# Transformer block: two feed-forward layers, two token mixers, memory attention

A Trainium2 kernel in Tile, and a series of changes to it. Each change is traced through the code, then its result is given.

The kernel runs one block over 256 tokens in two halves of 128 partitions, with the residual kept in `xs`. Weights and most activations are split into F32R `hi` and `lo` parts, and each product of split operands is three TensorE matmuls accumulated in PSUM. ScalarE and VectorE move the sums out, apply activations, softmax and gains, and `rstd_of` turns sums of squares into an inverse root mean square. Tiles come from tagged pools with a fixed number of slots, and reads and writes of tiles order the engines. `issue_after` and `after` add order within one engine's queue.

## The inputs

The reference program's inputs, by name, type and shape:

~~~text
x: float32 [1, 256, 1024]
mem: float32 [1, 256, 1024]
ffn1_pre_g: float32 [1, 1024]
ffn1_w_in: float32 [1, 1024, 5632]
ffn1_w_down: float32 [1, 2816, 1024]
ffn1_post_g: float32 [1, 1024]
mix_pre_g: float32 [1, 1024]
w_in: float32 [1, 1024, 9224]
hg_lb_logits: float32 [2, 8, 128]
hg_norm_g: float32 [1, 1024]
fox_f_bias: float32 [1, 8]
w_branch_a: float32 [1, 1024, 1024]
w_branch_b: float32 [1, 1024, 1024]
b_gate: float32 [1, 2048]
w_out: float32 [1, 1024, 1024]
mix_post_g: float32 [1, 1024]
mem_pre_g: float32 [1, 1024]
mem_kv_g: float32 [1, 1024]
w_mq: float32 [1, 1024, 1024]
w_mkv: float32 [1, 1024, 2048]
w_mo: float32 [1, 1024, 1024]
mem_post_g: float32 [1, 1024]
ffn2_pre_g: float32 [1, 1024]
ffn2_w_in: float32 [1, 1024, 5632]
ffn2_w_down: float32 [1, 2816, 1024]
ffn2_post_g: float32 [1, 1024]
~~~

## The kernel

This version passes the check below.

~~~python
import math
from contextlib import ExitStack, contextmanager
import concourse.bass as bass
import concourse.tile as tile
from concourse import mybir
from concourse.masks import make_identity
from concourse._compat import with_exitstack
F32 = mybir.dt.float32
F32R = mybir.dt.float32r
I32 = mybir.dt.int32
AF = mybir.ActivationFunctionType
ALU = mybir.AluOpType
AX = mybir.AxisListType
P = 128
D = 1024
T = 256
KB = D // P
D_FF = 2816
FC = 256
GF = 344
NFF = D_FF // FC
EPS = 1e-6
BIG = 1e30
LEVELS = (0, 1, 2, 4, 8, 16, 32)
STAG = 3
L_ACT = 21
L_F1 = 24
L_IA = 36
L_WO = 28
L_MK = 108
L_MO = 21
L_F2 = 44
L_OA = 20
F_T = (8, 26)
F_O = (27, 42)
L_Y = 16
M_O = (24, 36)
R_AT = (18, 52, 86, 120, 160, 206, 252, 298, 344)
WARM = 8
X_AT = 11
_ORDER = [
    ("f1_in", 4 * NFF), ("f1_dn", 2 * NFF),
    ("q_a", 8), ("f_a", 8), ("i_a", 8), ("q_b", 8), ("k_b", 8), ("v_b", 8),
    ("gates", 16), ("br_a", 8), ("br_b", 8), ("w_out", 8),
    ("mk", 8), ("mv", 8), ("mq", 8), ("mo", 8),
    ("f2_in", 4 * NFF), ("f2_dn", 2 * NFF),
]
_AT = {}
_n = 0
for _name, _cnt in _ORDER:
    _AT[_name] = _n
    _n += _cnt
N_UNITS = _n
@with_exitstack
def block_kernel(ctx: ExitStack, tc: tile.TileContext, wts, head_in, gf_in, x_in, mem_in, memT_in, cols, rows, fbias, masks, out):
    nc = tc.nc
    V, S, G, PE = nc.vector, nc.scalar, nc.gpsimd, nc.tensor
    cp = ctx.enter_context(tc.tile_pool(name="consts", bufs=1))
    wp = ctx.enter_context(tc.tile_pool(name="weights", bufs=4))
    mp = ctx.enter_context(tc.tile_pool(name="data", bufs=21))
    sp = ctx.enter_context(tc.tile_pool(name="small", bufs=8))
    dp = ctx.enter_context(tc.tile_pool(name="dram", bufs=1, space=bass.MemoryType.DRAM))
    pp = ctx.enter_context(tc.tile_pool(name="psum", bufs=2, space=bass.MemoryType.PSUM))
    log = []
    def MM(*args, **kw):
        log.append(PE.matmul(*args, **kw).ins)
    @contextmanager
    def after(i):
        with tc.high_priority(), tc.issue_after(log[min(i, len(log) - 1)]):
            yield
    count = [0]
    def nm(s):
        count[0] += 1
        return f"{s}_{count[0]}"
    def m4(shape, dt=F32, n="m"):
        return mp.tile(shape, dt, tag="m4", name=nm(n))
    def s1(n=1, dt=F32, name="s"):
        return sp.tile([P, n], dt, tag=f"s{n}", name=nm(name), bufs=16)
    def acc():
        return pp.tile([P, 512], F32, tag="acc", name=nm("acc"), bufs=4)
    def mm():
        return pp.tile([P, 512], F32, tag="mm", name=nm("mm"), bufs=2)
    def trp():
        return pp.tile([P, 512], F32, tag="tr", name=nm("tr"), bufs=2)
    cache = {}
    loads = []
    def parts_of():
        return [wp.tile([P, D], F32R, tag=t, name=nm(t), bufs=8) for t in ("hi", "lo")]
    def load_split(src, n=512):
        raw = wp.tile([P, D], F32, tag="raw", name=nm("raw"), bufs=4)
        hi, lo = parts_of()
        r, h, l = raw, hi, lo
        if n < 512:
            r, h, l = (p.rearrange("p (k n) -> p k n", k=2)[:, :, :n] for p in (raw, hi, lo))
        loads.append(nc.sync.dma_start(r, src).ins)
        S.copy(h, r)
        V.tensor_tensor(out=l, in0=r, in1=h.bitcast(F32), op=ALU.subtract)
        return hi, lo
    def unit(name, i):
        u = _AT[name] + i
        if u not in cache:
            cache[u] = load_split(wts[u - 4])
        return cache[u]
    def chunk(name, c):
        return [unit(name, 4 * c + i) for i in range(4)]
    def blk(units, kb, n=512):
        hi, lo = units[kb // 2]
        o = (kb % 2) * 512
        return hi[:, o : o + n], lo[:, o : o + n]
    def split(hi, lo, src):
        S.copy(hi, src)
        V.tensor_tensor(out=lo, in0=src, in1=hi.bitcast(F32), op=ALU.subtract)
    class Pair:
        def __init__(self, n=2):
            self.h, self.l = [], []
            for _ in range(n):
                self.more()
        def more(self):
            self.h.append(m4([P, 4, T], F32R, "hT"))
            self.l.append(m4([P, 4, T], F32R, "lT"))
        def hi(self, kb, a=0, b=T):
            return self.h[kb // 4][:, kb % 4, a:b]
        def lo(self, kb, a=0, b=T):
            return self.l[kb // 4][:, kb % 4, a:b]
    def proj_tok(ps, X, units, h, n=512):
        a, b = h * P, h * P + P
        for kb in range(KB):
            wh, wl = blk(units, kb, n)
            MM(ps, X.hi(kb, a, b), wh, start=(kb == 0), stop=False)
            MM(ps, X.hi(kb, a, b), wl, start=False, stop=False)
            MM(ps, X.lo(kb, a, b), wh, start=False, stop=(kb == KB - 1))
    def proj_col(ps, X, units, cb):
        a, b = cb * P, cb * P + P
        for kb in range(KB):
            wh, wl = blk(units, kb)
            MM(ps, wh[:, a:b], X.hi(kb), start=(kb == 0), stop=False)
            MM(ps, wh[:, a:b], X.lo(kb), start=False, stop=False)
            MM(ps, wl[:, a:b], X.hi(kb), start=False, stop=(kb == KB - 1))
    def proj_col2(X, units, cbs):
        ps = mm()
        for j, cb in enumerate(cbs):
            proj_col(ps[:, j * T : (j + 1) * T], X, units, cb)
        return ps.rearrange("p (c t) -> p c t", c=2)
    def bc(a, shape, dim):
        return a.unsqueeze(dim).to_broadcast(shape)
    ones = cp.tile([P, P], F32, name="ones")
    V.memset(ones, 1.0)
    ident = cp.tile([P, P], F32, name="ident")
    make_identity(nc, ident)
    warm = s1(name="warm")
    mhalf = cp.tile([P, 1], F32, name="mhalf")
    G.memset(mhalf, -0.5)
    xs = cp.tile([P, 2, D], F32, name="xs")
    cols_s = cp.tile([P, 64], F32, name="cols_s")
    fb_s = cp.tile([8, 1], F32, name="fb_s")
    masks_s = cp.tile([P, len(LEVELS), 64], I32, name="masks_s")
    junk = cp.tile([P, 512], F32, name="junk")
    G_F1, G_MIX, G_MEM, G_KV, G_F2, G_HG, C_LB = 0, 8, 16, 24, 32, 40, 48
    def rstd_of(s, factor=1.0):
        v = s1(name="v")
        G.tensor_scalar(out=v, in0=s[:, 0:1], scalar1=s[:, 1:2], scalar2=EPS / factor**2, op0=ALU.add, op1=ALU.add)
        r = s1(name="rstd")
        G.tensor_tensor(out=r, in0=v, in1=mhalf, op=ALU.pow)
        return r
    def ssq(dst, src, factor=1.0):
        S.activation(junk[:, : src.shape[-1]], src, AF.Square, scale=1.0 / (factor * math.sqrt(D)), accum_out=dst)
    def rstd_x(src):
        s = s1(2, name="ss2")
        for j in range(2):
            ssq(s[:, j : j + 1], src[j])
        return rstd_of(s)
    def x_halves(h):
        return [xs[:, h, 0:512], xs[:, h, 512:]]
    def row_of(r2):
        ps = trp()
        for h in range(2):
            dg = sp.tile([P, P], F32, tag="diag", name=nm("diag"), bufs=2)
            V.tensor_scalar(out=dg, in0=ident, scalar1=r2[h], scalar2=None, op0=ALU.mult)
            MM(ps[:, h * P : (h + 1) * P], ones, dg, start=True, stop=True)
        row = sp.tile([P, T], F32, tag="row", name=nm("row"), bufs=2)
        S.copy(row, ps[:, :T])
        return row
    def gain_split(X, kb, src, g, a=0, b=T, first=False):
        gs = cols_s[:, g + kb : g + kb + 1] if isinstance(g, int) else g
        if first:
            V.tensor_scalar(out=X.hi(kb, a, b), in0=src, scalar1=gs, scalar2=None, op0=ALU.mult)
        else:
            S.activation(X.hi(kb, a, b), src, AF.Copy, scale=gs)
        V.scalar_tensor_tensor(out=X.lo(kb, a, b), in0=src, scalar=gs, in1=X.hi(kb, a, b).bitcast(F32), op0=ALU.mult, op1=ALU.subtract)
    def to_T(X, src, h, g, qs=(0, 1)):
        for q in qs:
            ps = trp()
            for j in range(4):
                kb = 4 * q + j
                PE.transpose(ps[:, j * P : (j + 1) * P], src(kb), ident)
            for j in range(4):
                gain_split(X, 4 * q + j, ps[:, j * P : (j + 1) * P], g, h * P, h * P + P)
    def x_blocks(h):
        return lambda kb: xs[:, h, kb * P : (kb + 1) * P]
    def score_psum():
        return [p[:, a * T : (a + 1) * T] for p in (acc(), acc()) for a in range(2)]
    def load_row(i):
        r = m4([P, D], n="grow")
        nc.sync.dma_start(r, rows[i].partition_broadcast(P))
        return r
    def post(ps, h, grow, factor=1.0, store=False):
        s = s1(2, name="ss2")
        ts = []
        for j in range(2):
            ssq(s[:, j : j + 1], ps[j], factor)
            t = sp.tile([P, 512], F32, tag="z2", name=nm("post"), bufs=3)
            V.tensor_tensor(out=t, in0=ps[j], in1=grow[:, j * 512 : (j + 1) * 512], op=ALU.mult)
            ts.append(t)
        r = rstd_of(s, factor)
        for j, (t, xh) in enumerate(zip(ts, x_halves(h))):
            V.scalar_tensor_tensor(out=xh, in0=t, scalar=r, in1=xh, op0=ALU.mult, op1=ALU.add)
            if store:
                nc.sync.dma_start(out[h * P : (h + 1) * P, j * 512 : (j + 1) * 512], xh)
    def post_last(ps, h, grow, factor):
        s = s1(2, name="ss2")
        ts = []
        for j in range(2):
            ssq(s[:, j : j + 1], ps[j], factor)
            t = sp.tile([P, 512], F32, tag="z2", name=nm("post"), bufs=3)
            V.tensor_tensor(out=t, in0=ps[j], in1=grow[:, j * 512 : (j + 1) * 512], op=ALU.mult)
            ts.append(t)
        r = rstd_of(s, factor)
        for eng, a, b, queue in ((G, 512, 768, nc.scalar), (V, 0, 512, nc.sync), (V, 768, 1024, nc.sync)):
            xh = xs[:, h, a:b]
            t = ts[a // 512][:, a % 512 : a % 512 + b - a]
            if eng is G:
                S.activation(t, t, AF.Copy, scale=r)
                G.tensor_tensor(out=xh, in0=t, in1=xh, op=ALU.add)
            else:
                V.scalar_tensor_tensor(out=xh, in0=t, scalar=r, in1=xh, op0=ALU.mult, op1=ALU.add)
            queue.dma_start(out[h * P : (h + 1) * P, a:b], xh)
    def ffn(w_in, w_dn, X, r2, n_tok, i_row, first_half, second_half=None):
        acts = {}
        late = []
        ats = {}
        def flush(n):
            if late:
                c = late.pop(0)
                tr = trp()
                trv = tr.rearrange("p (j t) -> p j t", j=2)
                with after(n):
                    for h in range(2):
                        for j in range(2):
                            PE.transpose(trv[:, j, h * P : (h + 1) * P], ats[c, h][:, j * P : (j + 1) * P], ident)
                    split(acts[c][:, 0], acts[c][:, 1], trv)
        def act_evac(ps, c, h):
            sg = sp.tile([P, FC], F32, tag="c1", name=nm("sg"), bufs=7)
            S.activation(sg, ps[:, :FC], AF.Silu, scale=r2[h])
            a = sp.tile([P, FC], F32, tag="c1", name=nm("at"), bufs=7)
            V.scalar_tensor_tensor(out=a, in0=ps[:, FC:], scalar=r2[h], in1=sg, op0=ALU.mult, op1=ALU.mult)
            ats[c, h] = a
            if h == 1:
                late.append(c)
        def act_tok(c, h):
            ps = mm()
            proj_tok(ps, X, chunk(w_in, c), h)
            act_evac(ps, c, h)
        def act_first(c, bank):
            u = chunk(w_in, c)
            outs = [bank(), bank()]
            for kb in range(KB):
                wh, wl = blk(u, kb)
                for i in range(3):
                    for h in range(2):
                        a, b = h * P, h * P + P
                        x, w = ((X.hi(kb, a, b), wh), (X.lo(kb, a, b), wh), (X.hi(kb, a, b), wl))[i]
                        MM(outs[h], x, w, start=(kb == 0 and i == 0), stop=(kb == KB - 1 and i == 2))
            return outs
        def down(c, h, cols=((0, 512), (512, 1024))):
            act = acts[c]
            hs = slice(h * P, (h + 1) * P)
            for j in range(2):
                wh, wl = unit(w_dn, 2 * c + j)
                ah, al = act[:, 0, j, hs], act[:, 1, j, hs]
                for lo, up in cols:
                    for i, (a, w) in enumerate(((ah, wh), (ah, wl), (al, wh))):
                        MM(accs[h][lo // 512][:, lo % 512 : lo % 512 + up - lo], a, w[:, lo:up], start=(c == 0 and j == 0 and i == 0), stop=(c == NFF - 1 and j == 1 and i == 2))
        for c in range(n_tok):
            acts[c] = m4([P, 2, 2, T], F32R, "act")
        for h in range(2):
            m = len(log)
            for c in range(n_tok):
                act_tok(c, h)
            if h == 0 and n_tok:
                second_half(m)
        accs = None
        done = 0
        if callable(r2):
            outs = [act_first(c, acc) for c in range(2)]
            r2 = r2()
            for c in range(2):
                acts[c] = m4([P, 2, 2, T], F32R, "act")
                for h in range(2):
                    act_evac(outs[c][h], c, h)
            n_tok = 2
        for c in range(n_tok, NFF):
            acts[c] = m4([P, 2, 2, T], F32R, "act")
            if c == 2 and first_half:
                n = len(log)
                outs = act_first(c, mm)
                for h in range(2):
                    flush(n + L_ACT + 24 * h)
                    act_evac(outs[h], c, h)
            else:
                for h in range(2):
                    n = len(log)
                    act_tok(c, h)
                    if c == 2 or c > NFF - STAG + 1:
                        flush(n + L_ACT)
            if c == 6:
                grow = load_row(i_row)
                if first_half:
                    with tc.issue_after(loads[-1]):
                        nc.sync.dma_start(masks_s, masks)
            if accs is None:
                accs = [[acc(), acc()], [acc(), acc()]]
            while done < min(c - 1, NFF - STAG):
                n = len(log)
                for h in range(2):
                    down(done, h)
                flush(n + L_ACT)
                done += 1
        left, right = (0, 512), (512, 1024)
        m = len(log)
        for cut in (left, right):
            for c in range(NFF - STAG, NFF):
                down(c, 0, (cut,))
        flush(m + L_ACT)
        post(accs[0], 0, grow, 0.5, not first_half)
        m = len(log)
        if first_half:
            for c in range(NFF - STAG, NFF):
                down(c, 1)
            first_half(m)
            post(accs[1], 1, grow, 0.5)
        else:
            for cut in (left, right):
                for c in range(NFF - STAG, NFF):
                    down(c, 1, (cut,))
            post_last(accs[1], 1, grow, 0.5)
    X1 = Pair()
    heads = [wp.tile([P, D], F32, tag="raw" if kb < 4 else "extra", name=nm("head"), bufs=4) for kb in range(KB)]
    for kb in range(KB):
        loads.append(nc.sync.dma_start(heads[kb][:, : T + 512 + KB], head_in[kb]).ins)
    warm_last = S.activation(warm, ones[:, 0:1], AF.Silu).ins
    wps = trp()
    for _ in range(WARM):
        MM(wps[:, :P], ones, ones, start=True, stop=True)
    lo_last = warm_last
    for kb in range(KB):
        if kb % 2 == 0:
            cache[_AT["f1_in"] + kb // 2] = parts_of()
        hi, lo = (p[:, kb % 2 * 512 : kb % 2 * 512 + 512] for p in cache[_AT["f1_in"] + kb // 2])
        w = heads[kb][:, T : T + 512]
        with tc.issue_after(lo_last):
            S.copy(hi, w)
        gain_split(X1, kb, heads[kb][:, :T], heads[kb][:, T + 512 + kb : T + 512 + kb + 1], first=kb == 0)
        lo_last = V.tensor_tensor(out=lo, in0=w, in1=hi.bitcast(F32), op=ALU.subtract).ins
    def norm_1():
        with tc.issue_after(loads[X_AT]):
            for h in range(2):
                nc.sync.dma_start(xs[:, h], x_in[:, h])
        with tc.issue_after(loads[-1]):
            nc.sync.dma_start(cols_s, cols)
            nc.sync.dma_start(fb_s, fbias)
        return [rstd_x(x_halves(h)) for h in range(2)]
    X2 = Pair()
    r2 = [None, None]
    def half(X, r, h, g, *ms):
        for i, m in enumerate(ms):
            with after(m):
                to_T(X, x_blocks(h), h, g, (i,) if len(ms) == 2 else (0, 1))
        r[h] = rstd_x(x_halves(h))
    ffn("f1_in", "f1_dn", X1, norm_1, 0, 0, lambda m: half(X2, r2, 0, G_MIX, m + L_F1))
    iv = [m4([P, 2, 512], n="iv") for _ in range(2)]
    for h in range(2):
        m = len(log)
        for c in range(2):
            ps = mm()
            proj_tok(ps, X2, chunk("i_a", c), h)
            iv_last = S.activation(iv[c][:, h, :], ps, AF.Copy, scale=r2[h]).ins
        if h == 0:
            half(X2, r2, 1, G_MIX, m + L_IA)
    row2 = row_of(r2)
    lbv = cp.tile([P, 8], F32, name="lbv")
    olb = cp.tile([P, 8], F32, name="olb")
    l2 = cols_s[:, C_LB : C_LB + 16].rearrange("p (i h) -> p i h", i=2)
    lmx = s1(8, name="lmx")
    V.tensor_tensor(out=lmx, in0=l2[:, 0], in1=l2[:, 1], op=ALU.max)
    le = s1(16, name="le")
    V.tensor_tensor(out=le.rearrange("p (i h) -> p i h", i=2), in0=l2, in1=bc(lmx, [P, 2, 8], 1), op=ALU.subtract)
    with tc.issue_after(iv_last):
        S.activation(le, le, AF.Exp)
    lsum = s1(8, name="lsum")
    V.tensor_tensor(out=lsum, in0=le[:, 0:8], in1=le[:, 8:16], op=ALU.add)
    V.reciprocal(lsum, lsum)
    V.tensor_tensor(out=lbv, in0=le[:, 0:8], in1=lsum, op=ALU.mult)
    V.tensor_scalar(out=olb, in0=lbv, scalar1=-1.0, scalar2=1.0, op0=ALU.mult, op1=ALU.add)
    fT, kT_, qT_ = [], [], []
    for c in range(2):
        u = chunk("f_a", c)
        f, k = m4([P, 4, T], n="f"), m4([P, 4, T], n="k")
        for j in range(2):
            js = slice(2 * j, 2 * j + 2)
            ps = proj_col2(X2, u, (2 * j, 2 * j + 1))
            f_last = V.tensor_tensor(out=f[:, js], in0=ps, in1=bc(row2, [P, 2, T], 1), op=ALU.mult).ins
            S.activation(f[:, js], f[:, js], AF.Sigmoid)
            for i in (2 * j, 2 * j + 1):
                hd = 4 * c + i
                V.tensor_scalar(out=f[:, i], in0=f[:, i], scalar1=olb[:, hd : hd + 1], scalar2=lbv[:, hd : hd + 1], op0=ALU.mult, op1=ALU.add)
        V.tensor_scalar(out=k, in0=f, scalar1=-1.0, scalar2=1.0, op0=ALU.mult, op1=ALU.add)
        fT.append(f)
        kT_.append(k)
    for c in range(2):
        u = chunk("q_a", c)
        q = m4([P, 4, T], n="q")
        for j in range(2):
            js = slice(2 * j, 2 * j + 2)
            ps = proj_col2(X2, u, (2 * j, 2 * j + 1))
            z = sp.tile([P, 2, T], F32, tag="z2", name=nm("z2"), bufs=3)
            V.tensor_tensor(out=z, in0=ps, in1=bc(row2, [P, 2, T], 1), op=ALU.mult)
            S.activation(q[:, js], z, AF.Sigmoid)
            V.tensor_tensor(out=q[:, js], in0=q[:, js], in1=z, op=ALU.mult)
        qT_.append(q)
    masks32 = cp.tile([P, len(LEVELS) - 1, 32], I32, name="masks32")
    with tc.issue_after(f_last):
        V.tensor_tensor(out=masks32, in0=masks_s[:, : len(LEVELS) - 1, 0:32], in1=masks_s[:, : len(LEVELS) - 1, 32:64], op=ALU.bitwise_or)
    def odd(a, m):
        return a.rearrange("p (n i m) -> p n i m", i=2, m=m)[:, :, 1] if m else a
    def odd_even(g, m):
        Qv = qT_[g].rearrange("p h t -> p (h t)").rearrange("p (a i m) -> p a i m", i=2, m=m)[:, :, 1]
        Kv = kT_[g].rearrange("p h t -> p (h t)").rearrange("p (a i m) -> p a i m", i=2, m=m)[:, :, 0]
        return Qv, Kv
    class Rec:
        def __init__(self, g):
            self.g, self.f = g, fT[g]
            self.aux = m4([P, D], n="aux")
            self.ATd = self.aux[:, 256:512]
            self.T = [self.aux[:, 512:], sp.tile([P, T], F32, tag="tq", name=nm("tq"), bufs=2)]
            G.memset(self.ATd, 0.0)
            self.AT = self.f.rearrange("p h t -> p (h t)").rearrange("p (h b t) -> p h b t", h=4, b=2)
            self.cur = self.f.rearrange("p h t -> p (h t)")
            self.li = 0
        def products(self, m):
            K, Q = kT_[self.g], qT_[self.g]
            self.ps = acc()
            if m < 32:
                w = 16 if m else 32
                for i in range(4):
                    for b in range(2):
                        for k in range(4):
                            t0, o = 128 * b + 32 * k, (i * 2 + b) * w
                            MM(self.ps[32 * k : 32 * k + 32, o : o + w], K[:, i, t0 : t0 + 32], odd(Q[:, i, t0 : t0 + 32], m), start=True, stop=True, tile_position=(0, 32 * k))
            elif m == 32:
                for i in range(4):
                    for b in range(2):
                        for c in range(2):
                            t0, o = 128 * b + 64 * c, (i * 2 + b) * 32
                            MM(self.ps[64 * c : 64 * c + 32, o : o + 32], K[:, i, t0 : t0 + 32], Q[:, i, t0 + 32 : t0 + 64], start=True, stop=True, tile_position=(0, 64 * c))
            elif m == 64:
                for i in range(4):
                    for b in range(2):
                        t0 = 128 * b
                        MM(self.ps[64 * b : 64 * b + 64, i * 64 : i * 64 + 64], K[:, i, t0 : t0 + 64], Q[:, i, t0 + 64 : t0 + 128], start=True, stop=True)
            else:
                for i in range(4):
                    MM(self.ps[:, i * P : (i + 1) * P], K[:, i, 0:128], Q[:, i, 128:256], start=True, stop=True)
        def grow(self, m):
            K, Q = kT_[self.g], qT_[self.g]
            if m == 0:
                V.tensor_tensor(out=Q, in0=Q, in1=self.f, op=ALU.mult)
                return
            n = D // (2 * m)
            Tv = self.cur[:, : 2 * n].rearrange("p (a i) -> p a i", i=2)
            Qv, Kv = odd_even(self.g, m)
            V.tensor_tensor(out=Qv, in0=Qv, in1=bc(Tv[:, :, 0], [P, n, m], 2), op=ALU.mult)
            V.tensor_tensor(out=Kv, in0=Kv, in1=bc(Tv[:, :, 1], [P, n, m], 2), op=ALU.mult)
            if m < 64:
                nxt = self.T[self.li % 2]
                self.li += 1
                V.tensor_tensor(out=nxt[:, :n], in0=Tv[:, :, 0], in1=Tv[:, :, 1], op=ALU.mult)
                self.cur = nxt
            if m == 1:
                G.memset(self.AT[64:128, :, :, 0:64], 0.0)
                G.memset(self.AT[32:64, :, :, 0:32], 0.0)
                G.memset(self.AT[96:128, :, :, 64:96], 0.0)
        def keep(self, m, li):
            ps, AT = self.ps, self.AT
            if m == 0:
                V.copy_predicated(self.ATd.rearrange("p (a t) -> p a t", t=32), bc(masks32[:, li], [P, 8, 32], 1), ps[:, :256].rearrange("p (a t) -> p a t", t=32))
            elif m < 32:
                V.copy_predicated(odd(self.ATd, m), bc(odd(masks32[:, li], m), [P, 8, 16 // m, m], 1), ps[:, :128].rearrange("p (n m) -> p n m", m=m))
            elif m == 32:
                for k in range(4):
                    S.copy(AT[32 * k : 32 * k + 32, :, :, 32 * k : 32 * k + 32], self.ATd[32 * k : 32 * k + 32].rearrange("p (h b t) -> p h b t", h=4, b=2))
                for c in range(2):
                    S.copy(AT[64 * c : 64 * c + 32, :, :, 64 * c + 32 : 64 * c + 64], ps[64 * c : 64 * c + 32, :256].rearrange("p (h b t) -> p h b t", h=4, b=2))
            elif m == 64:
                for b in range(2):
                    S.copy(AT[0:64, :, b, 64:128], ps[64 * b : 64 * b + 64, :256].rearrange("p (h t) -> p h t", h=4))
            else:
                self.A128 = self.aux[:, 512:].rearrange("p (h t) -> p h t", h=4)
                S.copy(self.A128, ps.rearrange("p (h t) -> p h t", h=4))
    recs = [Rec(0), Rec(1)]
    r0 = len(log)
    Gt = [m4([P, D], n="G") for _ in range(2)]
    zf = [s1(8, name="zf") for _ in range(2)]
    for c in range(3):
        u = [load_split(gf_in[4 * c + i], GF) for i in range(4)]
        n = min(GF, D - c * GF)
        for h in range(2):
            ps = mm()
            proj_tok(ps[:, :GF], X2, u, h, GF)
            sg = sp.tile([P, 512], F32, tag="z2", name=nm("z2"), bufs=3)[:, :n]
            sig_last = S.activation(sg, ps[:, :n], AF.Sigmoid, scale=r2[h]).ins
            V.scalar_tensor_tensor(out=Gt[h][:, c * GF : c * GF + n], in0=ps[:, :n], scalar=r2[h], in1=sg, op0=ALU.mult, op1=ALU.mult)
            if n < GF:
                V.tensor_scalar(out=zf[h], in0=ps[:, n:GF], scalar1=r2[h], scalar2=None, op0=ALU.mult)
    fz = sp.tile([8, T], F32, tag="fz", name="fz", bufs=1)
    fa = sp.tile([8, T], F32, tag="fa", name="fa", bufs=1)
    cc = sp.tile([8, T], F32, tag="fz", name="cc", bufs=1)
    cd = dp.tile([8, T], F32, name="cd")
    def forget(m):
        pf = trp()
        with after(m):
            for h in range(2):
                PE.transpose(pf[0:8, h * P : (h + 1) * P], zf[h], ident)
        V.tensor_scalar(out=fz, in0=pf[0:8, :T], scalar1=fb_s, scalar2=None, op0=ALU.add)
        V.scalar_tensor_tensor(out=fa, in0=fz, scalar=-1.0, in1=fz, op0=ALU.mult, op1=ALU.max)
        with tc.issue_after(sig_last):
            S.activation(fa, fa, AF.Exp, scale=-1.0)
        S.activation(fa, fa, AF.Ln, bias=1.0)
        V.scalar_tensor_tensor(out=fa, in0=fz, scalar=0.0, in1=fa, op0=ALU.min, op1=ALU.subtract)
        V.tensor_tensor_scan(out=cc, data0=ones[0:8, 0:1].to_broadcast([8, T]), data1=fa, initial=0.0, op0=ALU.mult, op1=ALU.add)
        G.dma_start(cd, cc)
    kb_, qb_, vb_ = [], [], []
    for c in range(2):
        for name, lst, sc in (("k_b", kb_, 1.0), ("q_b", qb_, 1.0 / math.sqrt(128.0))):
            u = chunk(name, c)
            t = m4([P, 4, T], n=name)
            m = len(log)
            for j in range(2):
                ps = proj_col2(X2, u, (2 * j, 2 * j + 1))
                for i in range(2):
                    V.scalar_tensor_tensor(out=t[:, 2 * j + i], in0=ps[:, i], scalar=sc, in1=row2, op0=ALU.mult, op1=ALU.mult)
            lst.append(t)
            if c == 0 and name == "k_b":
                forget(m + 30)
    for li, m in enumerate(LEVELS + (64, 128)):
        with after(r0 + R_AT[li]):
            for r in recs:
                r.products(m)
            for r in recs:
                if m < 128:
                    r.grow(m)
            for r in recs:
                r.keep(m, li)
    ATs, A128s = [r.AT for r in recs], [r.A128 for r in recs]
    OA = Pair()
    for h in range(2):
        ps = [acc(), acc()]
        for hd in range(8):
            g, i = hd // 4, hd % 4
            isl = slice(i * P, (i + 1) * P)
            o = ps[g][:, isl]
            MM(o, ATs[g][:, i, h, :], iv[g][:, h, isl], start=True, stop=(h == 0))
            if h == 1:
                MM(o, A128s[g][:, i, :], iv[g][:, 0, isl], start=False, stop=True)
        r = rstd_x(ps)
        for j in range(2):
            V.scalar_tensor_tensor(out=Gt[h][:, j * 512 : (j + 1) * 512], in0=ps[j], scalar=r, in1=Gt[h][:, j * 512 : (j + 1) * 512], op0=ALU.mult, op1=ALU.mult)
    cbc = m4([P, 8, P], n="cbc")
    G.dma_start(cbc, cd[:, 0:P].partition_broadcast(P))
    cbm = []
    for g in range(2):
        t = m4([P, 4, T], n="cbm")
        G.dma_start(t, cd[4 * g : 4 * g + 4, :].partition_broadcast(P))
        tv = t.rearrange("p h (b s) -> p (h b) s", b=2)
        G.affine_select(out=tv, in_=tv, pattern=[[0, 8], [-1, P]], compare_op=ALU.is_ge, fill=BIG, base=0, channel_multiplier=1)
        cbm.append(t)
    ct = s1(16, name="ct")
    pc = trp()
    for h in range(2):
        PE.transpose(pc[:, h * 8 : h * 8 + 8], cc[:, h * P : (h + 1) * P], ident[0:8, 0:8])
    V.tensor_copy(ct, pc[:, :16])
    ps_, pT0s, pT1s = {}, [], []
    def fox_scores(g):
        k, q = kb_[g], qb_[g]
        for h in range(2):
            ns = P * (h + 1)
            if h == 0:
                pv = trp().rearrange("p (i s) -> p i s", i=4)
                pv = [pv[:, i] for i in range(4)]
                p = sp.tile([P, 4, P], F32, tag="z2", name=nm("p0"), bufs=3)
            else:
                pv = score_psum()
                p = m4([P, 4, T], n="p1")
            mx, sm = s1(4, name="mx"), s1(4, name="sm")
            for i in range(4):
                MM(pv[i], q[:, i, h * P : (h + 1) * P], k[:, i, :ns], start=True, stop=True)
            for i in range(4):
                hd = 4 * g + i
                c1 = ct[:, h * 8 + hd : h * 8 + hd + 1]
                if h == 1:
                    V.scalar_tensor_tensor(out=p[:, i, 0:P], in0=pv[i][:, 0:P], scalar=c1, in1=cbc[:, hd], op0=ALU.add, op1=ALU.subtract)
                ds_ = slice(h * P, (h + 1) * P)
                V.scalar_tensor_tensor(out=p[:, i, ds_], in0=pv[i][:, ds_], scalar=c1, in1=cbm[g][:, i, ds_], op0=ALU.add, op1=ALU.subtract)
            V.tensor_reduce(out=mx, in_=p, axis=AX.X, op=ALU.max, negate=True)
            for i in range(4):
                S.activation(p[:, i], p[:, i], AF.Exp, bias=mx[:, i : i + 1], accum_out=sm[:, i : i + 1])
            V.reciprocal(sm, sm)
            V.tensor_tensor(out=p, in0=p, in1=bc(sm, [P, 4, ns], 2), op=ALU.mult)
            ps_[g, h] = p
    def fox_pT(g):
        pT0 = m4([P, 4, T], n="pT0")
        pT1 = sp.tile([P, 4, P], F32, tag="pT1", name=nm("pT1"), bufs=1)
        for h in range(2):
            for b in range(h + 1):
                tr = trp()
                for i in range(4):
                    PE.transpose(tr[:, i * P : (i + 1) * P], ps_[g, h][:, i, b * P : (b + 1) * P], ident)
                trv = tr.rearrange("p (i s) -> p i s", i=4)
                if b == 0:
                    S.copy(pT0[:, :, h * P : (h + 1) * P], trv)
                else:
                    V.tensor_copy(pT1, trv)
        pT0s.append(pT0)
        pT1s.append(pT1)
    OB = Pair(0)
    def fox_out(g):
        v, pT0, pT1 = vb_[g], pT0s[g], pT1s[g]
        OB.more()
        for j in range(2):
            po = acc()
            for a in range(2):
                i = 2 * j + a
                isl = slice(i * P, (i + 1) * P)
                MM(po[:, a * T : (a + 1) * T], v[:, 0, isl], pT0[:, i], start=True, stop=False)
                MM(po[:, a * T + P : (a + 1) * T], v[:, 1, isl], pT1[:, i], start=False, stop=True)
            i2 = slice(2 * j, 2 * j + 2)
            split(OB.h[g][:, i2], OB.l[g][:, i2], po.rearrange("p (a t) -> p a t", a=2))
    fox_scores(0)
    fox_scores(1)
    for c in range(2):
        u = chunk("v_b", c)
        t = m4([P, 2, 512], n="v_b")
        for h in range(2):
            ps = mm()
            proj_tok(ps, X2, u, h)
            S.activation(t[:, h, :], ps, AF.Copy, scale=r2[h])
        vb_.append(t)
    for h in range(2):
        with after(len(log) - L_OA * (2 - h)):
            to_T(OA, lambda kb: Gt[h][:, kb * P : (kb + 1) * P], h, G_HG)
    zs = []
    def gates(c):
        u = chunk("gates", c)
        z = m4([P, 2, 512], n="zg")
        brow = wp.tile([P, D], F32, tag="extra", name=nm("brow"), bufs=4)[:, :512]
        with tc.issue_after(loads[-1]):
            nc.sync.dma_start(brow, rows[4 + c // 2, c % 2 * 512 : c % 2 * 512 + 512].partition_broadcast(P))
        for h in range(2):
            ps = mm()
            proj_tok(ps, X2, u, h)
            V.scalar_tensor_tensor(out=z[:, h], in0=ps, scalar=r2[h], in1=brow, op0=ALU.mult, op1=ALU.add)
        zs.append(z)
    m = len(log)
    gates(0)
    for g in range(2):
        with after(m + F_T[g]):
            fox_pT(g)
        with after(m + F_O[g]):
            fox_out(g)
    memT_s = [m4([P, 4, T], n="memT") for _ in range(2)]
    for j in range(2):
        nc.sync.dma_start(memT_s[j], memT_in[:, 4 * j : 4 * j + 4, :])
    M = Pair()
    for kb in range(KB):
        gain_split(M, kb, memT_s[kb // 4][:, kb % 4, :], G_KV)
    rm = []
    for h in range(2):
        ms = m4([P, D], n="ms")
        nc.sync.dma_start(ms, mem_in[:, h])
        rm.append(rstd_x([ms[:, 0:512], ms[:, 512:]]))
    for c in range(1, 4):
        gates(c)
    for c in (0, 2, 1, 3):
        S.activation(zs[c], zs[c], AF.Sigmoid)
    g2 = load_row(1)
    Y = Pair()
    def y_T(c, h, m):
        tr = trp()
        with after(m):
            for i in range(4):
                PE.transpose(tr[:, i * P : (i + 1) * P], zs[c][:, h, i * P : (i + 1) * P], ident)
            hs = slice(h * P, (h + 1) * P)
            split(Y.h[c][:, :, hs], Y.l[c][:, :, hs], tr.rearrange("p (i t) -> p i t", i=4))
    for c in range(2):
        for name, X, zc in (("br_a", OA, c), ("br_b", OB, 2 + c)):
            u = chunk(name, c)
            for h in range(2):
                z = zs[zc][:, h]
                m = len(log)
                ps = mm()
                proj_tok(ps, X, u, h)
                if zc != c and h == 1:
                    y_T(c, 0, m + L_Y)
                if zc == c and h == 0 and c:
                    y_T(c - 1, 1, m + L_Y)
                V.tensor_tensor(out=z, in0=ps, in1=z, op=ALU.mult)
                if zc != c:
                    za = zs[c][:, h]
                    V.tensor_tensor(out=za, in0=za, in1=z, op=ALU.add)
    def rows_proj(ps, X, name, h, kbs, cols=(0, 1)):
        a, b = h * P, h * P + P
        for kb in kbs:
            wh, wl = unit(name, kb)
            for n in cols:
                ns = slice(n * 512, (n + 1) * 512)
                for i, (xx, w) in enumerate(((X.hi(kb, a, b), wh), (X.hi(kb, a, b), wl), (X.lo(kb, a, b), wh))):
                    MM(ps[n], xx, w[:, ns], start=(kb == 0 and i == 0), stop=(kb == KB - 1 and i == 2))
    X3 = Pair()
    r3 = [None, None]
    po = [[acc(), acc()], [acc(), acc()]]
    m = len(log)
    for h in range(2):
        rows_proj(po[h], Y, "w_out", h, range(0, 4))
        if h == 0:
            y_T(1, 1, m + L_Y)
    rowm = row_of(rm)
    rows_proj(po[0], Y, "w_out", 0, range(4, 8))
    post(po[0], 0, g2)
    m = len(log)
    rows_proj(po[1], Y, "w_out", 1, range(4, 8))
    post(po[1], 1, g2)
    KM, QM, VM = Pair(0), Pair(0), Pair(0)
    m = len(log)
    for c in range(2):
        u = chunk("mk", c)
        KM.more()
        for j in range(2):
            js = slice(2 * j, 2 * j + 2)
            ps = proj_col2(M, u, (2 * j, 2 * j + 1))
            t = sp.tile([P, 2, T], F32, tag="z2", name=nm("km"), bufs=3)
            V.tensor_tensor(out=t, in0=ps, in1=bc(rowm, [P, 2, T], 1), op=ALU.mult)
            split(KM.h[c][:, js], KM.l[c][:, js], t)
            if j == 0:
                half(X3, r3, c, G_MEM, m + (L_WO, L_MK)[c], m + (L_WO, L_MK)[c] + 16)
    for c in range(2):
        u = chunk("mq", c)
        QM.more()
        for j in range(2):
            js = slice(2 * j, 2 * j + 2)
            ps = proj_col2(X3, u, (2 * j, 2 * j + 1))
            split(QM.h[c][:, js], QM.l[c][:, js], ps)
    def mem_v(c):
        u = chunk("mv", c)
        VM.more()
        for h in range(2):
            ps = mm()
            proj_tok(ps, M, u, h)
            vh = VM.h[c].rearrange("p a t -> p (a t)")[:, h * 512 : (h + 1) * 512]
            vl = VM.l[c].rearrange("p a t -> p (a t)")[:, h * 512 : (h + 1) * 512]
            S.activation(vh, ps, AF.Copy, scale=rm[h])
            V.scalar_tensor_tensor(out=vl, in0=ps, scalar=rm[h], in1=vh.bitcast(F32), op0=ALU.mult, op1=ALU.subtract)
    mem_v(0)
    pT = Pair()
    for h in range(2):
        a, b = h * P, (h + 1) * P
        sc = s1(name="sc")
        V.tensor_scalar(out=sc, in0=r3[h], scalar1=1.0 / 16.0, scalar2=None, op0=ALU.mult)
        pv = score_psum()
        for i in range(4):
            for j in range(2):
                kb = 2 * i + j
                MM(pv[i], QM.hi(kb, a, b), KM.hi(kb), start=(j == 0), stop=False)
                MM(pv[i], QM.hi(kb, a, b), KM.lo(kb), start=False, stop=False)
                MM(pv[i], QM.lo(kb, a, b), KM.hi(kb), start=False, stop=(j == 1))
        mx, sm = s1(4, name="mx"), s1(4, name="sm")
        for i in range(4):
            V.tensor_reduce(out=mx[:, i : i + 1], in_=pv[i], axis=AX.X, op=ALU.max, negate=True)
        V.tensor_scalar(out=mx, in0=mx, scalar1=sc, scalar2=None, op0=ALU.mult)
        p = m4([P, 4, T], n="pm")
        for i in range(4):
            S.activation(p[:, i], pv[i], AF.Exp, bias=mx[:, i : i + 1], scale=sc, accum_out=sm[:, i : i + 1])
        V.reciprocal(sm, sm)
        V.tensor_tensor(out=p, in0=p, in1=bc(sm, [P, 4, T], 2), op=ALU.mult)
        for sb in range(2):
            tr = trp()
            for i in range(4):
                PE.transpose(tr[:, i * P : (i + 1) * P], p[:, i, sb * P : (sb + 1) * P], ident)
            split(pT.h[sb][:, :, a:b], pT.l[sb][:, :, a:b], tr.rearrange("p (i s) -> p i s", i=4))
    g3 = load_row(2)
    AO = Pair()
    def mem_out(i):
        ps = trp()
        for j in range(2):
            o = ps[:, j * T : (j + 1) * T]
            for sb in range(2):
                n = sb * 512 + (2 * (i % 2) + j) * P
                vh = VM.h[i // 2][:, n // T, n % T : n % T + P]
                vl = VM.l[i // 2][:, n // T, n % T : n % T + P]
                MM(o, vh, pT.h[sb][:, i], start=(sb == 0), stop=False)
                MM(o, vl, pT.h[sb][:, i], start=False, stop=False)
                MM(o, vh, pT.l[sb][:, i], start=False, stop=(sb == 1))
        i2 = slice(2 * (i % 2), 2 * (i % 2) + 2)
        split(AO.h[i // 2][:, i2], AO.l[i // 2][:, i2], ps.rearrange("p (a t) -> p a t", a=2))
    m = len(log)
    mem_v(1)
    for i in range(2):
        with after(m + M_O[i]):
            mem_out(i)
    for i in range(2, 4):
        mem_out(i)
    X4 = Pair()
    r4 = [None, None]
    po = [[acc(), acc()], [acc(), acc()]]
    for kb in range(3):
        for h in range(2):
            rows_proj(po[h], AO, "mo", h, (kb,))
    for n in range(2):
        rows_proj(po[0], AO, "mo", 0, range(3, KB), (n,))
    post(po[0], 0, g3)
    m = len(log)
    rows_proj(po[1], AO, "mo", 1, range(3, KB))
    half(X4, r4, 0, G_F2, m + L_MO)
    post(po[1], 1, g3)
    def second(m):
        half(X4, r4, 1, G_F2, m + L_F2)
    ffn("f2_in", "f2_dn", X4, r4, 2, 3, None, second)
def _layout(inputs):
    import numpy as np
    a = {k: np.asarray(v) for k, v in inputs.items()}
    f32 = np.float32
    def by_cols(w):
        n = w.shape[1] // 512
        return w.reshape(4, 2, P, n, 512).transpose(3, 0, 2, 1, 4).reshape(n * 4, P, D)
    def ff_cols(w):
        w = w.reshape(4, 2, P, 2, NFF, FC).transpose(4, 0, 2, 1, 3, 5)
        return w.reshape(NFF * 4, P, D)
    def by_rows(w):
        return w.reshape(-1, P, D)
    wi = a["w_in"][0]
    names = ("q_a", "f_a", "i_a", "g_a", "q_b", "k_b", "v_b")
    parts = {n: by_cols(wi[:, i * D : (i + 1) * D]) for i, n in enumerate(names)}
    gf = np.concatenate([wi[:, 3 * D : 4 * D], wi[:, 7 * D : 7 * D + 8]], axis=1)
    gf = gf.reshape(4, 2, P, 3, GF).transpose(3, 0, 2, 1, 4).reshape(12, P, 2, GF)
    parts["gates"] = by_cols(wi[:, 7 * D + 8 :])
    parts["br_a"] = by_cols(a["w_branch_a"][0])
    parts["br_b"] = by_cols(a["w_branch_b"][0])
    parts["w_out"] = by_rows(a["w_out"][0])
    parts["mk"] = by_cols(a["w_mkv"][0][:, :D])
    parts["mv"] = by_cols(a["w_mkv"][0][:, D:])
    parts["mq"] = by_cols(a["w_mq"][0])
    parts["mo"] = by_rows(a["w_mo"][0])
    for f in ("1", "2"):
        parts[f"f{f}_in"] = ff_cols(a[f"ffn{f}_w_in"][0])
        parts[f"f{f}_dn"] = by_rows(a[f"ffn{f}_w_down"][0])
    wts = np.concatenate([parts[n] for n, _ in _ORDER], axis=0)
    def nat(x):
        return x[0].reshape(2, P, D).transpose(1, 0, 2)
    def tra(x):
        return x[0].T.reshape(KB, P, T).transpose(1, 0, 2)
    def col(v):
        return v.reshape(-1, P).T
    cols = np.concatenate(
        [col(a[n][0]) for n in ("ffn1_pre_g", "mix_pre_g", "mem_pre_g", "mem_kv_g", "ffn2_pre_g", "hg_norm_g")]
        + [a["hg_lb_logits"].reshape(16, P).T],
        axis=1,
    )
    rows = np.stack([a[n][0] for n in ("ffn1_post_g", "mix_post_g", "mem_post_g", "ffn2_post_g")] + list(a["b_gate"][0].reshape(2, D)))
    s = np.arange(P)[:, None] % 64
    t = np.arange(64)[None, :]
    masks = np.stack(
        [((s == t) if m == 0 else ((s // m) % 2 == 0) & (t // m == s // m + 1)).astype(np.int32) for m in LEVELS], axis=1
    )
    xT = tra(a["x"])
    gain = col(a["ffn1_pre_g"][0])
    head = np.stack(
        [np.concatenate([xT[:, kb], wts[kb // 2][:, kb % 2 * 512 : kb % 2 * 512 + 512], gain], axis=1) for kb in range(KB)]
    )
    r = {
        "wts": wts[4:], "head": head, "gf": gf, "x": nat(a["x"]), "mem": nat(a["mem"]), "memT": tra(a["mem"]),
        "cols": cols, "rows": rows, "fbias": a["fox_f_bias"][0].reshape(8, 1), "masks": masks,
    }
    return {k: np.ascontiguousarray(v) for k, v in r.items()}
def kernel(**inputs):
    import concourse.bacc as _bacc
    from concourse.bass_utils import run_bass_kernel_spmd as _run
    nc = _bacc.Bacc("TRN2", target_bir_lowering=False, num_devices=1, dynamic_dma_scratch_size=4096)
    arrays, args = {}, []
    for name, a in _layout(inputs).items():
        arrays[f"in_{name}_dram"] = a
        args.append(nc.dram_tensor(f"in_{name}_dram", a.shape, mybir.dt.from_np(a.dtype), kind="ExternalInput").ap())
    args.append(nc.dram_tensor("out_0_dram", (T, D), F32, kind="ExternalOutput").ap())
    with tile.TileContext(nc) as tc:
        block_kernel(tc, *args)
    r = _run(nc, [arrays], core_ids=[0])
    return r.results[0]["out_0_dram"].reshape(1, T, D)
~~~

## The check

Each version is built for the chip and then run in the instruction-level simulator with its race detector on. The run must end, and the outputs must be finite and agree with the reference within bounds. A version can fail by a data race (a PSUM bank conflict among them), a semaphore race, a deadlock, NaN or inf, wrong values, a read of memory that it has not written, or a refusal by the build. The simulator fills memory that was never written with NaN and refuses most reads of bytes that still belong to an earlier tile. Tile gives a tile its slot at its first write; tiles of one tag take their slots in the order in which the code first writes them, while other ready work may be reordered; a deadlock over slots is found when the kernel is built.

## Change 1, to the kernel above

~~~diff
--- before.py
+++ after.py
@@ -20,6 +20,7 @@
 GF = 344
 NFF = D_FF // FC
 EPS = 1e-6
+SC_RSTD = 0.375
 BIG = 1e30
 LEVELS = (0, 1, 2, 4, 8, 16, 32)
 STAG = 3
@@ -148,22 +149,34 @@
     ident = cp.tile([P, P], F32, name="ident")
     make_identity(nc, ident)
     warm = s1(name="warm")
-    mhalf = cp.tile([P, 1], F32, name="mhalf")
-    G.memset(mhalf, -0.5)
     xs = cp.tile([P, 2, D], F32, name="xs")
     cols_s = cp.tile([P, 64], F32, name="cols_s")
     fb_s = cp.tile([8, 1], F32, name="fb_s")
     masks_s = cp.tile([P, len(LEVELS), 64], I32, name="masks_s")
     junk = cp.tile([P, 512], F32, name="junk")
     G_F1, G_MIX, G_MEM, G_KV, G_F2, G_HG, C_LB = 0, 8, 16, 24, 32, 40, 48
-    def rstd_of(s, factor=1.0):
+    def rstd_of(s, scaled=True):
         v = s1(name="v")
-        G.tensor_scalar(out=v, in0=s[:, 0:1], scalar1=s[:, 1:2], scalar2=EPS / factor**2, op0=ALU.add, op1=ALU.add)
+        V.tensor_scalar(out=v, in0=s[:, 0:1], scalar1=s[:, 1:2], scalar2=D * EPS, op0=ALU.add, op1=ALU.add)
+        y = s1(name="y")
+        V.tensor_scalar(out=y.bitcast(I32), in0=v.bitcast(I32), scalar1=-0.5, scalar2=1597463007.0, op0=ALU.mult, op1=ALU.add)
+        t = s1(name="t")
+        V.scalar_tensor_tensor(out=t, in0=v, scalar=y, in1=y, op0=ALU.mult, op1=ALU.mult)
+        z = s1(name="y")
+        V.scalar_tensor_tensor(out=z, in0=t, scalar=3.0, in1=y, op0=ALU.subtract, op1=ALU.mult)
+        t = s1(name="t")
+        V.scalar_tensor_tensor(out=t, in0=v, scalar=z, in1=z, op0=ALU.mult, op1=ALU.mult)
+        w = s1(name="t")
+        V.scalar_tensor_tensor(out=w, in0=t, scalar=40.0 / 3.0, in1=t, op0=ALU.subtract, op1=ALU.mult)
+        y = s1(name="y")
+        V.scalar_tensor_tensor(out=y, in0=w, scalar=80.0, in1=z, op0=ALU.add, op1=ALU.mult)
+        if not scaled:
+            return y
         r = s1(name="rstd")
-        G.tensor_tensor(out=r, in0=v, in1=mhalf, op=ALU.pow)
+        V.tensor_scalar(out=r, in0=y, scalar1=-SC_RSTD, scalar2=None, op0=ALU.mult)
         return r
-    def ssq(dst, src, factor=1.0):
-        S.activation(junk[:, : src.shape[-1]], src, AF.Square, scale=1.0 / (factor * math.sqrt(D)), accum_out=dst)
+    def ssq(dst, src):
+        S.activation(junk[:, : src.shape[-1]], src, AF.Square, accum_out=dst)
     def rstd_x(src):
         s = s1(2, name="ss2")
         for j in range(2):
@@ -207,11 +220,11 @@
         s = s1(2, name="ss2")
         ts = []
         for j in range(2):
-            ssq(s[:, j : j + 1], ps[j], factor)
+            ssq(s[:, j : j + 1], ps[j])
             t = sp.tile([P, 512], F32, tag="z2", name=nm("post"), bufs=3)
-            V.tensor_tensor(out=t, in0=ps[j], in1=grow[:, j * 512 : (j + 1) * 512], op=ALU.mult)
+            V.scalar_tensor_tensor(out=t, in0=ps[j], scalar=-factor * SC_RSTD, in1=grow[:, j * 512 : (j + 1) * 512], op0=ALU.mult, op1=ALU.mult)
             ts.append(t)
-        r = rstd_of(s, factor)
+        r = rstd_of(s, scaled=False)
         for j, (t, xh) in enumerate(zip(ts, x_halves(h))):
             V.scalar_tensor_tensor(out=xh, in0=t, scalar=r, in1=xh, op0=ALU.mult, op1=ALU.add)
             if store:
@@ -220,11 +233,24 @@
         s = s1(2, name="ss2")
         ts = []
         for j in range(2):
-            ssq(s[:, j : j + 1], ps[j], factor)
+            ssq(s[:, j : j + 1], ps[j])
+            if j == 0:
+                sums = s1(name="v")
+                V.tensor_scalar(out=sums, in0=s[:, 0:1], scalar1=D * EPS, scalar2=None, op0=ALU.add)
+            else:
+                y = s1(name="y")
+                S.activation(y, s[:, 1:2], AF.Sqrt, bias=sums)
+                v = s1(name="v")
+                V.tensor_tensor(out=v, in0=s[:, 1:2], in1=sums, op=ALU.add)
             t = sp.tile([P, 512], F32, tag="z2", name=nm("post"), bufs=3)
-            V.tensor_tensor(out=t, in0=ps[j], in1=grow[:, j * 512 : (j + 1) * 512], op=ALU.mult)
+            V.scalar_tensor_tensor(out=t, in0=ps[j], scalar=-factor * 16.0, in1=grow[:, j * 512 : (j + 1) * 512], op0=ALU.mult, op1=ALU.mult)
             ts.append(t)
-        r = rstd_of(s, factor)
+        z = s1(name="y")
+        V.reciprocal(z, y)
+        t = s1(name="t")
+        V.scalar_tensor_tensor(out=t, in0=v, scalar=z, in1=z, op0=ALU.mult, op1=ALU.mult)
+        r = s1(name="y")
+        V.scalar_tensor_tensor(out=r, in0=t, scalar=3.0, in1=z, op0=ALU.subtract, op1=ALU.mult)
         for eng, a, b, queue in ((G, 512, 768, nc.scalar), (V, 0, 512, nc.sync), (V, 768, 1024, nc.sync)):
             xh = xs[:, h, a:b]
             t = ts[a // 512][:, a % 512 : a % 512 + b - a]
~~~

The change replaces the GpSimd power in `rstd_of` with a VectorE bit-level estimate and polynomial refinement over unscaled sums, and gives `post_last` a `Sqrt`, reciprocal and one refinement step. Two things are to be checked: whether the signs and constants, `SC_RSTD` and `-factor * 16.0` included, multiply out to factor/rms on every path, and whether the added `s1` tiles obtain slots while long-lived ones stay held.

`ssq` now squares without a scale, so v = Σx² + 1024·EPS. With y1 = y(3 - v·y²)/2 and u = v·y1², the first step leaves z = -2·y1 and the next `t` is 4u. Then (`w` + 80) times `z` is -(256/3)·y1·(3u² - 10u + 15)/8, the cubic step to -(256/3)/sqrt(v).

The scaled return multiplies by -0.375: 32/sqrt(v) = 1/rms. `post` carries -factor·0.375 in `t`, and `post_last` pairs -factor·16 with r = -2/sqrt(v); both give factor·32/sqrt(v). The Trainium skill (VectorE: DVE Perf Modes) says integers are computed in fp32. The seed's lost low bits are small beside its 3.4 percent error, which the two steps take below 1e-7.

A full call writes eight tiles of tag `s1`: v, y, t, z, t, w, y, r. `warm` is written once and then free. Beside a full call, most is held at the second `rm`: both `r2` for the later `gates`, and `rm[0]`. Three and eight make eleven of `bufs=16`, so each first write gets a slot.

Verdict: it passes the check.

Result: the version passed the check.

## Change 2, on top of change 1

~~~diff
--- before.py
+++ after.py
@@ -149,6 +149,8 @@
     ident = cp.tile([P, P], F32, name="ident")
     make_identity(nc, ident)
     warm = s1(name="warm")
+    mhalf = cp.tile([P, 1], F32, name="mhalf")
+    G.memset(mhalf, -0.5)
     xs = cp.tile([P, 2, D], F32, name="xs")
     cols_s = cp.tile([P, 64], F32, name="cols_s")
     fb_s = cp.tile([8, 1], F32, name="fb_s")
@@ -276,7 +278,10 @@
                     split(acts[c][:, 0], acts[c][:, 1], trv)
         def act_evac(ps, c, h):
             sg = sp.tile([P, FC], F32, tag="c1", name=nm("sg"), bufs=7)
-            S.activation(sg, ps[:, :FC], AF.Silu, scale=r2[h])
+            silu = S.activation(sg, ps[:, :FC], AF.Silu, scale=r2[h])
+            if c == NFF - 1 and h == 1 and not first_half:
+                with tc.issue_after(silu.ins):
+                    S.activation(warm, ones[:, 0:1], AF.Sqrt)
             a = sp.tile([P, FC], F32, tag="c1", name=nm("at"), bufs=7)
             V.scalar_tensor_tensor(out=a, in0=ps[:, FC:], scalar=r2[h], in1=sg, op0=ALU.mult, op1=ALU.mult)
             ats[c, h] = a
~~~

The change restores the `mhalf` constant and its memset and, in the second `ffn`, issues a `Sqrt` activation into `warm` behind the last `Silu` of `act_evac`. Two things are to be checked: whether the `s1` slots left beside a `warm` tile held until that write suffice for all the tiles of `rstd_of`, and whether the `issue_after` edge on `silu.ins` leaves an order the scheduler can satisfy.

In the version it starts from, a full `rstd_of` writes eight tiles of tag `s1`: v, y, t, z, t, w, y and r. `warm` is now written at the start and once more near the end, so it keeps one of 16 slots between. The most held across a call is at the second `rm`: `r2[0]` and `r2[1]`, wanted by the later `gates`, and `rm[0]`. One, three and eight make twelve, and four slots stay free. `mhalf` takes 32 bytes a partition in `consts`; its memset is its only access.

The new branch is entered once, at c = 10 and h = 1 of the second `ffn`, where `first_half` is None. `silu` reads PSUM and `r4[1]` and writes `sg`; the `Sqrt` reads `ones` and writes `warm`. The edge goes from one ScalarE instruction to a later one, and `silu` needs nothing that the `Sqrt` makes, so an order exists.

The function change is safe as well: the Trainium skill (ScalarE: Activation LUTs) says the compiler puts a table load before every activation that needs one.

Verdict: it passes the check.

Result: the version passed the check.

## Change 3, to the kernel above

~~~diff
--- before.py
+++ after.py
@@ -220,11 +220,24 @@
         s = s1(2, name="ss2")
         ts = []
         for j in range(2):
-            ssq(s[:, j : j + 1], ps[j], factor)
+            ssq(s[:, j : j + 1], ps[j])
+            if j == 0:
+                sums = s1(name="v")
+                V.tensor_scalar(out=sums, in0=s[:, 0:1], scalar1=D * EPS, scalar2=None, op0=ALU.add)
+            else:
+                y = s1(name="y")
+                S.activation(y, s[:, 1:2], AF.Sqrt, bias=sums)
+                v = s1(name="v")
+                V.tensor_tensor(out=v, in0=s[:, 1:2], in1=sums, op=ALU.add)
             t = sp.tile([P, 512], F32, tag="z2", name=nm("post"), bufs=3)
-            V.tensor_tensor(out=t, in0=ps[j], in1=grow[:, j * 512 : (j + 1) * 512], op=ALU.mult)
+            V.scalar_tensor_tensor(out=t, in0=ps[j], scalar=-factor * 16.0, in1=grow[:, j * 512 : (j + 1) * 512], op0=ALU.mult, op1=ALU.mult)
             ts.append(t)
-        r = rstd_of(s, factor)
+        z = s1(name="y")
+        V.reciprocal(z, y)
+        t = s1(name="t")
+        V.scalar_tensor_tensor(out=t, in0=v, scalar=z, in1=z, op0=ALU.mult, op1=ALU.mult)
+        r = s1(name="y")
+        V.scalar_tensor_tensor(out=r, in0=t, scalar=3.0, in1=z, op0=ALU.subtract, op1=ALU.mult)
         for eng, a, b, queue in ((G, 512, 768, nc.scalar), (V, 0, 512, nc.sync), (V, 768, 1024, nc.sync)):
             xh = xs[:, h, a:b]
             t = ts[a // 512][:, a % 512 : a % 512 + b - a]
~~~

The change rewrites `post_last` to form the inverse root with a `Sqrt` activation, a reciprocal and one refinement step, using `D * EPS` and `-factor * 16.0`, while `ssq` and `rstd_of` keep their definitions. Two things are to be checked: whether the refinement's sign and factor of two cancel against the scalar in `t`, and whether the sums that `ssq` leaves in `s` have the scale those constants assume.

`t` is scaled by `-factor * 16.0`. After the reciprocal z = 1/sqrt(v), the line with `scalar=3.0` gives r = (v·z² - 3)·z, which is -2/sqrt(v) because v·z² is 1. The minus signs cancel and 2·16 makes 32, so the residual update adds factor·32/sqrt(v) times the branch. That is factor/rms when v is the full sum of squares plus 1024·EPS, since sqrt(1024) = 32.

`ssq` still reads `scale=1.0 / (factor * math.sqrt(D))`, and here it is called with `factor` at 1.0. ScalarE squares x/32, so the columns of `s` add up to the mean m and not to 1024·m. `sums` adds `D * EPS`, about 1.02e-3, to the first column, and v = m + 1.02e-3.

The update is then factor·32/sqrt(m + 1.02e-3) where factor/sqrt(m + 1e-6) is due. The factor of 32 is spent twice, once in `ssq` and once in the constants; the oversized epsilon is a smaller second error. `post_last` handles h = 1 of the second `ffn`, so rows 128 to 255 of `out` receive a branch up to 32 times too large.

Verdict: it gives wrong values.

Result: the version gave wrong values.

~~~text
output 0 (1, 256, 1024): relative error 1.665e+01 (under 2e-2 is asked for); farthest at (0, 221, 725): 308.4312438964844 for 12.314725875854492
~~~
